# A change to a kernel

A Trainium2 kernel in raw Bass. Each change is traced through the code before it is run; then its result is given, and at the end why.

## The inputs

From the reference program:

~~~python
D_MODEL = 1024
BATCH = 1
SEQ = 512
DEPTH = 2
HEAD_DIM = 64
ATTN_HEADS = 8
ATTN_KV_HEADS = 2
ATTN_GROUP = ATTN_HEADS // ATTN_KV_HEADS
WINDOW = 128
ATTN_BLOCK = 128
ROPE_THETA = 10000.0
RET_HEADS = 4
RET_DK = 64
RET_DV = 64
RET_CHUNK = 128
GLA_HEADS = 4
GLA_DK = 32
GLA_DV = 64
GLA_CHUNK = 64
GLA_GATE_RANK = 16
GLA_GATE_NORMALIZER = 16.0
EPS = 1e-6
ATTN_W = ATTN_HEADS * HEAD_DIM
RET_W = RET_HEADS * RET_DV
GLA_W = GLA_HEADS * GLA_DV
D_MIX = ATTN_W + RET_W + GLA_W
IN_SIZES = (
    ATTN_HEADS * HEAD_DIM, ATTN_KV_HEADS * HEAD_DIM, ATTN_KV_HEADS * HEAD_DIM, ATTN_W,
    RET_HEADS * RET_DK, RET_HEADS * RET_DK, RET_HEADS * RET_DV, RET_W,
    GLA_HEADS * GLA_DK, GLA_HEADS * GLA_DK, GLA_HEADS * GLA_DV, GLA_W,
    GLA_GATE_RANK,
)
D_IN = sum(IN_SIZES)
IN_SPLITS = [int(s) for s in np.cumsum(IN_SIZES)[:-1]]
Q_BLOCK = 128
LN_EPS = 1e-5
RMS_EPS = 1e-5
N_BUCKETS = 32
MAX_DISTANCE = 2048
N_BIAS_COLS = 16
A_HEADS = 4
A_QK = 64
A_V = 128
D_V = 64
def setup_inputs(seed=0):
    out = dict(first_inputs(seed))
    for name, value in second_inputs(seed + 1).items():
        if name != "x":
            out[name + "_2"] = value
    return out
def setup_inputs(seed=0):
    import zlib
    import numpy as np
    out = dict(_drawn_inputs(seed))
    spreads = {}
    factors = {'pre_norm_gain': 3.238,
     'post_norm_gain': 5.763,
     'attn_sinks': 8.0,
     'gla_gate_b': 8.0,
     'gla_norm_gain': 7.901,
     'ev_lambda_2': 3.077,
     'ev_subln_2': 8.0,
     'od_cmp_pe_2': 7.821,
     'od_q_norm_2': 8.0,
     'od_kv_norm_2': 8.0,
     'ffn_conv_b_2': 8.0}
    for name, (base, spread) in spreads.items():
        noise = np.random.default_rng([zlib.crc32(name.encode()), seed]).standard_normal(out[name].shape)
        drawn = base * np.exp(spread * noise) if base else spread * noise
        out[name] = jnp.asarray(drawn.astype(out[name].dtype))
    for name, factor in factors.items():
        out[name] = (out[name] * factor).astype(out[name].dtype)
    return out
~~~

## The kernel

This version passes the check below. Parts that the changes do not touch are left out, as marked.

~~~python
from contextlib import ExitStack
import numpy as np
import concourse.bass as bass
from concourse import mybir
F32 = mybir.dt.float32
F32R = mybir.dt.float32r
I32 = mybir.dt.int32
ACT = mybir.ActivationFunctionType
ALU = mybir.AluOpType
AX = mybir.AxisListType
P = 128
T = 512
# ... lines 13 to 15 left out
KD = D // P
# ... lines 17 to 24 left out
TILE = T * 4
HSPAN = 896
BUCKETS = 32
WIDEST = 1280
NTILES = 34
# ... lines 30 to 37 left out
VEC_LEN = int(VEC_AT[-1])
# ... lines 39 to 79 left out
class Side:
    def __init__(self):
        self.given, self.taken, self.last = {}, {}, None
        self.job = self.seg = self.turn = self.group = self.sq = self.step = 0
        self.emptied = {"act": 0, "dve": 0}
        self.first = self.depth = self.base = 0
    def signals(self, sem):
        self.given[id(sem)] = self.given.get(id(sem), 0) + 1
        self.last = (sem, self.given[id(sem)])
        return sem
    def after(self, sem, n=1):
        self.taken[id(sem)] = self.taken.get(id(sem), 0) + n
        return self.taken[id(sem)]
    def emptied_by(self, by):
        self.emptied[by] += 1
        self.job += 1
    def begins(self, depth, base=0):
        self.first, self.depth, self.base = self.job, depth, base
    def bank(self):
        return self.base + (self.job - 1 - self.first) % self.depth
def build(nc, io, cst, out, stop=None):
    ctx = ExitStack()
    with ctx:
        ends = {"end": -(-nc.sbuf_base // 32) * 32}
# ... lines 104 to 106 left out
        def split(name, tiles, offset):
            return nc.alloc_sbuf_tensor_at(name, [P, tiles, T], F32R, offset=offset)
        X = sb("X", [KD, T])
        H = sb("H", [KD, T])
        Z = sb("Z", [NTILES, T])
        BIAS = sb("BIAS", [8 * HSPAN])
        RING = sb("RING", [2 * SLOTS, 8, P])
        S = sb("S", [2, WIDEST])
        E = sb("E", [2, WIDEST])
        ends["end"] += 64
# ... lines 117 to 122 stand in the diff
        WLO = [nc.alloc_sbuf_tensor_at(f"WLO{i}", [P, 8, P], F32R, offset=ends["RING"] + (SLOTS + 2 * i + 1) * 2 * TILE)
               for i in range(2)]
        MROPE = sb("MROPE", [2, T])
        MATS = sb("MATS", [8, P])
        SMALL = sb("SMALL", [1000])
        VECTORS = [[(0, 8, io["c"].rearrange("o (k p) -> (o k) p", p=P)),
# ... lines 129 to 140 left out
        VEC = sb("VEC", [366])
        TINY = sb("TINY", [160])
        RS = sb("RS", [T])[:, :]
        PS = ctx.enter_context(nc.psum_tensor("PS", [P, 8, T], F32))
        SCR = nc.dram_tensor("bias_vectors", [16, VEC_LEN], F32, kind="Internal").ap()
        IDN, STACK, ROT32, ONES_D, ONES_64, ONES_128, ONES_384, ONES_256 = (MATS[:, i, :] for i in range(8))
        EPS6, EPS5, ONE = TINY[:, 0:1], TINY[:, 1:2], TINY[:, 2:3]
# ... lines 148 to 159 left out
        QG, KVG, SUBG = VEC[:, 120:123], VEC[:, 123:125], VEC[:, 125:126]
# ... lines 161 to 181 left out
        CAUSAL = SMALL[:, 0:512]
        KCT = SMALL[:, 512:574]
# ... lines 184 to 191 stand in the diff
        SQM2 = STAT[:, 2:5:2, :]
        MEAN_PS, MSQ_PS = PS[:, 4, :], PS[:, 5, :]
        RT = S[:, 1, 512:1024]
        NORM_SQ, NORM_RS = Z[:, 20:25, :], Z[:, 25:27, :]
        HALVES = [STAT[:, i, :] for i in range(4)]
# ... lines 197 to 207 left out
        HOT_CUTS = [(c, min(T, VEC_LEN - c)) for c in range(0, VEC_LEN, T)]
# ... lines 209 to 215 left out
        WSPLIT = ends["RING"] + SLOTS * 2 * TILE
# ... lines 217 to 223 left out
        ET_SLOTS = [spare(f"ETW{i}", WSPLIT + i * TILE, [4, P])[:, :, :] for i in range(8)] \
# ... lines 225 to 228 left out
        pe_step, act_step, dve_step = sem("pe_step"), sem("act_step"), sem("dve_step")
# ... lines 230 to 239 left out
        w_hi, w_split, w_used, hi_ready, lo_ready = (sem(n) for n in ("w_hi", "w_split", "w_used", "hi_ready", "lo_ready"))
        acc_ready, acc_free_act, acc_free_dve = sem("acc_ready"), sem("acc_free_act"), sem("acc_free_dve")
        at_scores, at_free, at_max, at_exp, at_probs, at_turned, at_turn_free, at_values, at_mixed = (
            sem(f"at_{n}") for n in ("scores", "free", "max", "exp", "probs", "turned", "turn_free", "values", "mixed"))
        sq_ready, sq_used, rstd_ready, normed = sem("sq_ready"), sem("sq_used"), sem("rstd_ready"), sem("normed")
# ... lines 245 to 256 left out
        def at(part, d0):
            return (d0,) + part[1:]
        def job(kind, chunks, src, dst, how="copy", by="act", m=P, **more):
            return dict(kind=kind, chunks=chunks, src=src, dst=dst, how=how, by=by, m=m, **more)
        def feat(w, c0, src, dst, m=P, nk=KD, **more):
            chunks = [[cols(w, c0, m, k0, min(8, nk - k0))] for k0 in range(0, nk, 8)]
            return job("F", chunks, src, dst, m=m, **more)
# ... lines 264 to 276 left out
        def turned_jobs(jobs):
            return followed(jobs, lambda j: dict(kind="V", chunks=[], of=j, by="act", how=j.get("late", "turned"),
                                                 to=j.get("to", j["dst"])))
        def turned_halves(jobs, cos, sin):
            return followed([dict(j, how="halves") for j in jobs],
                            lambda j: dict(kind="N", chunks=[], of=j, cos=cos, sin=sin, by="dve", how="turn"))
        def with_rope(jobs, rot, cos, sin):
# ... lines 284 to 289 stand in the diff
            if s in ("proj", "out", "odd_out"):
                return [H[:, k, :] for k in range(KD)]
            if s == "even_out":
                return [H[:, k, :] for k in range(6)]
            if s in ("even_in", "odd_in", "up", "store"):
                return [X[:, k, :] for k in range(KD)]
            return [z(CQ + k) for k in range(5)] if s == "odd_up" else []
# ... lines 297 to 310 left out
        def first_jobs(l):
# ... lines 312 to 321 left out
            jobs += [feat(w, 768 + 128 * i, src, z(AG + i), how="silu") for i in range(4)]
            jobs += [feat(w, 2048 + 128 * i, src, z(RG + i), how="silu") for i in range(2)]
            jobs += [feat(w, 2816 + 128 * i, src, z(GG + i), how="silu") for i in range(2)]
            return jobs
# ... lines 326 to 332 stand in the diff
            jobs = [feat(w, 128 * i, src, z(QA + i)) for i in range(4)]
            jobs += [feat(w, 512 + 128 * i, src, z(KA + i)) for i in range(4)]
            jobs += turned_jobs([feat(w, 1024 + 128 * i, src, z(VA + i)) for i in range(4)])
            for br in range(3):
                jobs += [feat(w, 1536 + 768 * br + 128 * i, src, z(BQ + 2 * br + i)) for i in range(2)]
# ... lines 338 to 341 left out
        def odd_jobs():
# ... lines 343 to 353 left out
            turned = dict(kind="R", chunks=[], of=stacked, rot=ROT32, cos=MROPE[:, 0, :], sin=MROPE[:, 1, :], by="dve")
            cq = [feat(w, 1304 + 128 * i, src, z(CQ + i), square=i) for i in range(3)]
            ckv = [feat(w, 1688 + 128 * i, src, z(CKV + i), square=3 + i) for i in range(2)]
            windows, normed = (dict(kind="N", chunks=[], of=j, by="dve", how=how) for j, how in ((cv, "windows"), (ckv[1], "norms")))
            sums = [dict(kind="Q", chunks=[], by="act", how="rstd", first=a, n=n, ones=ones)
# ... lines 359 to 406 left out
        def unit(groups, turns, values, dst, scale, joint=False, diff=False, gates=None, late=False):
            c, side, at = 0, any(g["side"] for g in groups), 0
# ... lines 409 to 421 left out
        def group(q, k, n, bias, side=False):
# ... lines 423 to 443 left out
        def even_units():
            got = []
            for h0 in (0, 2):
                for b in UNIT_BLOCKS:
                    n = (b + 1) * B
                    bias = back(BFULL4[:, h0:h0 + 2, :], b * B + 127, n)
                    groups = [group([[half(QA + 2 * m + h0 // 2, h, b * B, B)] for h in range(2)],
                                    [[half(KA + 2 * m + h0 // 2, h, 0, n)] for h in range(2)], n, bias) for m in range(2)]
                    turns = fours([(a, kb * B, B) for kb in range(b + 1) for a in range(2)])
                    values = [(a, ztok(VA + h0 + a, kb, 0, P)) for kb in range(b + 1) for a in range(2)]
                    got.append(unit(groups, turns, values, H[:, h0:h0 + 2, b * B:b * B + B], 64 ** -0.5, diff=True))
            for t in range(2):
                for b in UNIT_BLOCKS:
                    groups, turns, values, c = [], [], [], 0
# ... lines 458 to 470 left out
        def odd_units():
            got = []
            for t in range(4):
                g = t // 2
                for b in UNIT_BLOCKS:
# ... lines 476 to 480 left out
                    bias = back(BFULL8[:, 2 * t:2 * t + 2, :], B * b + 511, n)
                    groups += [group(q, [[Z[r, kt + (g + a) % 2, 0:n]] for a, r in enumerate(rows)], n, bias) for kt in (SK, WK)]
                    values = [(a, VC[:, g, :]) for a in range(2)]
                    turns = []
# ... lines 485 to 492 left out
            for t in range(4):
                for b in UNIT_BLOCKS:
                    n = (b + 1) * B
                    r0 = [32 * ((2 * t + a) % 4) for a in range(2)]
                    q = [[half(QN + t, a, b * B, B), Z[r0[a]:r0[a] + 32, QR + t // 2, b * B:b * B + B]] for a in range(2)]
                    k = [[half(KN + t, a, 0, n), Z[r0[a]:r0[a] + 32, KR, 0:n]] for a in range(2)]
                    bias = back(CAUSAL, b * B + 127, n).unsqueeze(1).broadcast_to([P, 2, n])
                    turns = fours([(a, kb * B, B) for kb in range(b + 1) for a in range(2)])
# ... lines 501 to 508 stand in the diff
            for u in UNITS["even_mix"] + UNITS["odd_mix"]:
                u["n"], n_unit = n_unit, n_unit + 1
# ... lines 511 to 516 left out
                    seen.append(n_free)
                n_max += u["side"] + 1 if not u["joint"] else 1
                n_exp += len(u["softmaxes"])
# ... lines 520 to 533 stand in the diff
        else:
            stages += [("store", 0)]
        def jobs_of(s, l):
            plans = {"mix": lambda: mod_steps(l), "proj": lambda: first_jobs(l),
                     "out": lambda: out_jobs(io["w_out"][l], 8, "copy"), "even_in": even_jobs,
                     "even_out": lambda: out_jobs(io["ev_w_out_2"][0], 6, "res"),
                     "odd_in": odd_jobs, "odd_up": mla_jobs,
                     "odd_out": lambda: out_jobs(io["od_w_out_2"][0], 8, "res"),
                     "up": lambda: up_jobs(l), "down": lambda: down_jobs(l)}
# ... lines 543 to 555 stand in the diff
            return sum(KD - 2 for t, _ in stages[:stages.index((s, l))] if t in TAILS + ("mod",))
        def reused(base, k):
            return base + max(1, k - 2)
# ... lines 559 to 585 left out
        def _(pool):
# ... lines 587 to 610 left out
        def _(sp):
# ... lines 612 to 652 left out
        def _(pe):
            me = Side()
            mm = nc.tensor.matmul
# ... lines 656 to 665 left out
            def done(ins):
# ... lines 667 to 673 left out
            def products(bank, i2, i, k, last, src):
                hi, lo = src(k)
# ... lines 676 to 678 left out
            def first_two(jobs, n, lag, at_step, also):
                banks, at = [begin(j["by"]) for j in jobs], at_split[0]
# ... lines 681 to 713 left out
            def linear(jobs, n_inputs, tail=None, meet=None, lag=LAG, at_step=None, also=None):
# ... lines 715 to 718 left out
                for j in jobs:
# ... lines 720 to 741 left out
                    elif j["kind"] == "F":
                        k, total = 0, sum(parts[0][2] for parts in j["chunks"])
                        for parts in j["chunks"]:
                            nk, i2 = parts[0][2], at_split[0] % 2
# ... lines 746 to 763 left out
                    elif j["kind"] == "G":
                        w, nk = slot(j["chunks"][0])
# ... lines 766 to 772 left out
                    elif j["kind"] == "C":
                        if j["kv"] == 0 and j["h"] == 0:
                            pe.wait_ge(cmp_ready, me.after(cmp_ready))
                        for a, parts in enumerate(j["chunks"]):
                            w, nk = slot(parts)
# ... lines 778 to 780 left out
                    elif j["kv"] == 0:
                        w, nk = slot(j["chunks"][0])
                        for i in range(2):
                            ins = mm(bank[:, 0:62], w[:, i, :], H1[:, i, :], start=(i == 0), stop=(i == 1))
                    else:
                        w, nk = slot(j["chunks"][0])
# ... lines 787 to 796 left out
            def attention(units):
# ... lines 798 to 806 left out
                def turn(u, i):
                    if i == 0:
                        pe.wait_ge(at_probs, u["probs"])
                    at = u["turn"] + i
                    if at:
                        pe.wait_ge(at_turn_free, at)
                    buf = SE[u["n"] % 4]
                    for x, (a, c, w) in enumerate(u["turns"][i]):
                        c += a * u["width"]
                        ins = nc.tensor.transpose(PS[0:w, 6, x * B:x * B + B], buf[:, c:c + w], IDN)
                    ins.then_inc(at_turned, 1)
                def values(u):
# ... lines 819 to 825 stand in the diff
                        for i, ((b, v), probs) in enumerate(zip(u["values"], blocks)):
                            if a is not None and b != a:
                                continue
                            out = PS[:, 7, b * B:b * B + B] if u["diff"] else PS[64 * b:64 * b + 64, 7, 0:B]
# ... lines 830 to 835 stand in the diff
                    groups = units[i + 1]["groups"] if i + 1 < n else []
                    for x in range(max(len(turns), len(groups))):
                        if x < len(turns):
                            turn(units[i - 3], x)
                        if x < len(groups):
# ... lines 841 to 846 stand in the diff
                    u = todo[i]
                    if n0 + i:
                        pe.wait_ge(swa_free, n0 + i)
                    for a in range(2):
                        mm(PS[:, a, 0:u["n"]], u["q"][a], u["k"][a], start=True, stop=True).then_inc(swa_scores, 1)
                def turn(i):
# ... lines 853 to 1029 left out
            def gla_head_sums(squares, l):
                pe.wait_ge(mod_added, group_count(l, len(GROUPS[l]) - 1))
                for i in range(2):
                    pe.wait_ge(sq_ready, squares + i + 1)
                    mm(PS[:, 6 + i, :], ONES_64, GLA_SQ[:, i, :], start=True, stop=True).then_inc(gla_sums, 1)
            def mixers(l):
# ... lines 1036 to 1038 left out
                for _ in range(MIX_SLOTS):
                    next(window)
                    next(state)
# ... lines 1042 to 1048 stand in the diff
                if s == "mod":
                    pe.wait_ge(first_in, C_IN)
                    bank = begin("act")
                    done(nc.tensor.transpose(bank[:, 0:56], VROWS[0:56, 0:P], IDN[0:56, 0:56]))
# ... lines 1053 to 1124 left out
        def _(act):
# ... lines 1126 to 1129 left out
            def take():
                me.emptied_by("act")
                act.wait_ge(acc_ready, me.job)
                return PS[:, me.bank(), :]
            def square(dst, src, k, used):
                if k >= 2:
                    act.wait_ge(*used)
                fn(dst, src, ACT.Square).then_inc(me.signals(sq_ready), 1)
            def rstd(dst, src, eps):
                fn(dst, src, ACT.Ln, bias=eps).then_inc(me.signals(act_step), 1)
                act.wait_ge(*me.last)
                fn(dst, dst, ACT.Exp, scale=-0.5).then_inc(me.signals(rstd_ready), 1)
            def shifted(tiles, bias, split=True):
                for k, t in enumerate(tiles):
                    act.wait_ge(normed, me.after(normed))
                    fn(HI[:, k, :] if split else t, t, ACT.Identity, bias=bias(k), scale=1.0).then_inc(me.signals(hi_ready), 1)
# ... lines 1146 to 1156 stand in the diff
                                            ap=[[1, P], [VEC_LEN, view.shape[1]], [1, view.shape[2]]])) \
                    .then_inc(bias_in, 16)
            n_bias, n_hi, at_split, chunks = [0], [0], [0], split_chunks()
            def weights(upto):
                while n_hi[0] < min(upto, len(chunks)):
                    raw, landed, _, _ = chunks[n_hi[0]]
# ... lines 1163 to 1165 left out
                    fn(WHI[n_hi[0] % 2][:, 0:raw.shape[1], :], raw, ACT.Copy).then_inc(w_hi, 1)
# ... lines 1167 to 1172 left out
            def linear(jobs, l, tail=None, late=None, hold=False, early=False):
                n, upto = 0, at_split[0] + sum(len(j["chunks"]) for j in jobs if j["kind"] == "F") if hold else len(chunks)
                weights(at_split[0] + 1)
                for i, j in enumerate(jobs):
# ... lines 1177 to 1210 left out
                    elif how == "halves":
                        if n_halves[0] >= 4:
                            act.wait_ge(halves_used, n_halves[0] - 3)
                        to = HALVES[n_halves[0] % 4]
# ... lines 1215 to 1252 left out
                    elif how == "vc":
                        fn(VC, bank[0:31, 0:128].rearrange("p (g d) -> p g d", g=2), ACT.Copy) \
                            .then_inc(me.signals(acc_free_act), 1)
                    elif how == "conv":
                        fn(GPAD[:, n % 2, 2:T + 2], bank, ACT.Copy).then_inc(me.signals(acc_free_act), 1)
                        n += 1
                weights(min(at_split[0] + 2, upto))
                if tail is not None and jobs[0]["how"] == "res":
                    act.wait_ge(mean_kept, me.after(mean_kept))
                    fn(MEAN2, MEAN, ACT.Square).then_inc(me.signals(mean_sq), 1)
# ... lines 1263 to 1268 left out
            def attention(units):
                def exp(u, i):
                    if i == 0:
                        act.wait_ge(at_max, u["maxima"])
                    a, c, w, at = u["softmaxes"][i]
                    c += a * u["width"]
                    x = SE[u["n"] % 4][:, c:c + w]
# ... lines 1276 to 1297 stand in the diff
                        if x < len(exps):
# ... lines 1299 to 1304 stand in the diff
                def exps(i):
                    n = todo[i]["n"] + 1
                    act.wait_ge(swa_max, n0 + i + 1)
                    for a in range(2):
                        at = 2 * (i % 3) + a
                        fn(pair_e(i % 3, a, n), PAIR_S[:, i % 3, a, 0:n], ACT.Exp, bias=NMAX[:, at:at + 1], scale=1.0,
                            accum_out=DEN[:, at:at + 1]).then_inc(me.signals(swa_exp), 1)
# ... lines 1312 to 1316 left out
                def mixed(i):
                    t, b = todo[i]["t"], todo[i]["b"]
                    act.wait_ge(swa_values, 2 * (n0 + i + 1))
                    fn(H[:, t, b * B:b * B + B], PS[:, 5, 0:B], ACT.Copy).then_inc(me.signals(swa_mixed), 1)
                def normalise(i):
                    n, r = todo[i]["n"], i % 3
                    act.wait_ge(swa_recip, n0 + i + 1)
                    for a in range(2):
                        e = pair_e(r, a, n)
                        fn(e, e, ACT.Copy, scale=RDEN[:, 2 * r + a:2 * r + a + 1]).then_inc(me.signals(swa_probs), 1)
# ... lines 1327 to 1418 left out
            def ret_squares():
                for t in range(2):
                    act.wait_ge(*me.last)
                    fn(RET_SQ[:, t, :], H[:, 4 + t, :], ACT.Square).then_inc(me.signals(sq_ready), 1)
            def ret_rstd():
                for t in range(2):
                    fn(RET_RS[:, t, :], take(), ACT.Ln, bias=EPS6).then_inc(me.signals(acc_free_act), 1)
                act.wait_ge(*me.last)
                fn(RET_RS, RET_RS, ACT.Exp, scale=-0.5).then_inc(me.signals(rstd_ready), 1)
            def gla_rstd(l):
                act.wait_ge(*me.last)
                act.preload_act_table(ACT.Ln)
                for t in range(2):
                    fn(GLA_SQ[:, t, :], H[:, 6 + t, :], ACT.Square).then_inc(me.signals(sq_ready), 1)
                act.wait_ge(gla_sums, 2 * (l + 1))
# ... lines 1434 to 1459 stand in the diff
                    hankel(BFULL8, 0, 0, 0)
                if s == "mod":
                    for c0, n, src in VECTORS[0]:
# ... lines 1463 to 1472 left out
                    fn(VEC[:, 0:56], bank[:, 0:56], ACT.Copy).then_inc(me.signals(acc_free_act), 1)
# ... lines 1474 to 1500 left out
                if s == "prenorm":
                    for k in range(KD):
                        act.wait_ge(normed, me.after(normed))
# ... lines 1504 to 1512 left out
                elif s == "store":
                    shifted(inputs_of(s), lambda k: LNB[:, 3, k:k + 1], False)
                    for k in range(KD):
                        me.emptied_by("act")
                        act.wait_ge(acc_ready, me.job)
                        fn(XIN[:, :, k * P:k * P + P], PS[:, k % 4, :].rearrange("p (b f) -> p b f", b=NB), ACT.Copy) \
                            .then_inc(me.signals(row_ready), 1)
                elif s != "mod":
                    if s == "proj":
# ... lines 1522 to 1527 stand in the diff
                           (HEADS_OF[s, l], n_lows) if (s, l) in HEADS_OF else None, s in HOLDS, s in HOLDS + ("odd_in",))
                    n_lows += len(inputs_of(s))
                if s == "even_in":
                    act.wait_ge(side_dve, me.after(side_dve))
                    act.wait_ge(*me.last)
                    fn(LTMP[:, 2:4], LTMP[:, 0:2], ACT.Exp).then_inc(me.signals(side_act), 1)
# ... lines 1534 to 1539 left out
        def _(dve):
            me = Side()
            tt, ts, stt = nc.vector.tensor_tensor, nc.vector.tensor_scalar, nc.vector.scalar_tensor_tensor
            def take():
                me.emptied_by("dve")
                dve.wait_ge(acc_ready, me.job)
                return PS[:, me.bank(), :]
# ... lines 1547 to 1572 left out
            def turned_by_halves(j):
                d, to = j["of"]["dst"], HALVES[n_halves[0] % 4]
# ... lines 1575 to 1577 left out
                tt(to, to, j["sin"], ALU.mult).then_inc(me.signals(dve_step), 1)
                tt(d, d, j["cos"], ALU.mult).then_inc(me.signals(dve_step), 1)
                dve.wait_ge(*me.last)
                if "swapped" in j["of"]:
                    for a in range(2):
                        r, o = slice(64 * a, 64 * a + 64), slice(64 - 64 * a, 128 - 64 * a)
                        tt(j["of"]["swapped"][o, :], d[r, :], to[r, :], ALU.add).then_inc(me.signals(dve_step), 1)
                    dve.wait_ge(*me.last)
                tt(d, d, to, ALU.add).then_inc(me.signals(halves_used), 1)
            n_halves = [0]
            def squared(n, squares):
                dve.wait_ge(sq_ready, squares + n)
# ... lines 1590 to 1594 left out
                    dve.sem_inc(sum_ready, 1)
            def rstd_known():
                dve.wait_ge(rstd_ready, me.after(rstd_ready))
# ... lines 1598 to 1607 stand in the diff
                for k in range(KD + 1):
                    if k < KD:
                        if k >= N_CENTRED:
                            centred(k)
                        dve.wait_ge(*me.last)
                        stt(X[:, k, :], X[:, k, :], LNG[:, n, k:k + 1], RS, ALU.mult, ALU.mult) \
                            .then_inc(me.signals(normed), 1)
# ... lines 1615 to 1617 left out
            def weights(upto):
                while n_lo[0] < min(upto, len(chunks)):
                    raw, i2 = chunks[n_lo[0]][0], n_lo[0] % 2
                    nk = raw.shape[1]
                    n_lo[0] += 1
                    dve.wait_ge(w_hi, n_lo[0])
                    tt(WLO[i2][:, 0:nk, :], raw, WHI[i2][:, 0:nk, :], ALU.subtract).then_inc(me.signals(w_split), 1)
# ... lines 1625 to 1673 left out
            def attention(units):
# ... lines 1675 to 1701 left out
                def normalise(u):
# ... lines 1703 to 1716 left out
                    if u["diff"]:
# ... lines 1718 to 1722 left out
                        for a in range(2):
                            e0, e1 = (buf[:, a * u["width"] + m * w:a * u["width"] + m * w + w] for m in range(2))
                            stt(e0, e0, rden[:, 2 * a:2 * a + 1], e1, ALU.mult, ALU.add).then_inc(me.signals(at_probs), 1)
                        return
# ... lines 1727 to 1738 stand in the diff
                def scaled(i):
                    u, r = todo[i], i % 3
# ... lines 1741 to 1760 left out
            def state_lane(l):
# ... lines 1762 to 1915 left out
                for t in range(2):
# ... lines 1917 to 1919 left out
                    tt(H[:, 6 + t, :], H[:, 6 + t, :], z(GG + t), ALU.mult).then_inc(me.signals(normed), 1)
# ... lines 1921 to 1923 left out
            def mixers(l):
                window, state = swa_lane(l), state_lane(l)
                next(state)
                for _ in range(MIX_SLOTS):
                    next(window)
                    next(state)
# ... lines 1930 to 1942 stand in the diff
                nc.vector.tensor_copy(z(29), z(22).bitcast(I32)).then_inc(me.signals(dve_step), 1)
                for n in range(2):
                    r, c, turns = z(23 + 3 * n), z(24 + 3 * n), z(25 + 3 * n)
# ... lines 1946 to 1948 left out
                    ts(turns, r, float(1 / (2 * np.pi)), whole, ALU.mult, ALU.add).then_inc(me.signals(dve_step), 1)
                    dve.wait_ge(*me.last)
                    ts(turns, turns, whole, None, ALU.subtract).then_inc(me.signals(dve_step), 1)
                    for part in parts:
                        dve.wait_ge(*me.last)
                        stt(r, turns, -part, r, ALU.mult, ALU.add).then_inc(me.signals(dve_step), 1)
                    dve.wait_ge(*me.last)
                    ts(r, r, 3.1415925, -3.1415925, ALU.min, ALU.max).then_inc(me.signals(dve_step), 1)
                    dve.wait_ge(*me.last)
                    stt(c, r, -1.0, r, ALU.mult, ALU.min) \
                        .then_inc(me.signals(dve_step), 1)
# ... lines 1960 to 1966 stand in the diff
                    nc.vector.memset(SEL, 0.0).then_inc(me.signals(dve_step), 1)
                    dve.wait_ge(*me.last)
# ... lines 1969 to 1972 left out
                    nc.vector.memset(EPS5, 1e-5).then_inc(me.signals(dve_step), 1)
# ... lines 1974 to 1976 left out
                    for k in range(KD):
                        bank = take()
                        nc.vector.tensor_copy(X[:, k, :], bank).then_inc(me.signals(acc_free_dve), 1)
                        if k >= 2:
                            dve.wait_ge(sq_ready, k)
# ... lines 1982 to 2029 left out
                else:
# ... lines 2031 to 2035 left out
                    if s == "proj":
                        nc.vector.memset(z(GAT), 1.0).then_inc(me.signals(gates_open), 1)
                        for k in range(KD + 1):
                            if k < KD:
                                dve.wait_ge(*me.last)
                                stt(H[:, k, :], X[:, k, :], GA[:, k:k + 1], RS, ALU.mult, ALU.mult) \
                                    .then_inc(me.signals(normed), 1)
# ... lines 2043 to 2046 left out
                    elif s == "even_in":
                        dve.wait_ge(*me.last)
                        tt(GB, MOD[1][:, 16:24], POSTG[:, 1, :], ALU.mult).then_inc(me.signals(dve_step), 1)
                        for k in range(KD + 1):
                            if k < KD:
                                dve.wait_ge(*me.last)
                                stt(z(k), z(k), GB[:, k:k + 1], RS, ALU.mult, ALU.mult).then_inc(me.signals(dve_step), 1)
                                dve.wait_ge(*me.last)
                                tt(X[:, k, :], X[:, k, :], z(k), ALU.add).then_inc(me.signals(normed), 1)
                            if k:
# ... lines 2057 to 2062 stand in the diff
                    linear(jobs_of(s, l), l, squares_before(s, l) if s in TAILS else None, s in HOLDS)
                    if s not in TAILS + HOLDS:
                        weights(at_split[0] + 2)
# ... lines 2066 to 2069 left out
                    elif s in TAILS:
# ... lines 2071 to 2077 left out
                        tt(RS, MSQ_PS, MEAN2, ALU.subtract).then_inc(me.signals(var_ready), 1)
# ... lines 2079 to 2105 left out
def kernel(**inputs):
# ... lines 2107 to 2110 left out
    for name in _INS:
        a = np.ascontiguousarray(inputs[name])
        arrays["in_" + name] = a
        io[name] = nc.dram_tensor("in_" + name, a.shape, mybir.dt.from_np(a.dtype), kind="ExternalInput").ap()
# ... lines 2115 to 2121 left out
~~~

## The check

Each version is built for the chip and then run in the instruction-level simulator with its race detector on. The run must end, and the outputs must be finite and agree with the reference within bounds. A version can fail by a data race, a semaphore race, a deadlock, NaN or inf, wrong values, a read of memory that it has not written, or a refusal by the build. The simulator fills memory that was never written with NaN and refuses most reads of bytes that still belong to an earlier tile.

## Change 1, to the kernel above

~~~diff
--- before.py
+++ after.py
@@ -117,6 +117,7 @@
         ET = sb("ET", [2, WIDEST // B, B])
         HI = split("HI", 8, ends["E"] + 2 * TILE)
         LO = split("LO", 8, ends["H"])
+        HI_MIXED = split("HI_MIXED", 8, ends["Z"])
         HIDDEN = split("HIDDEN", 2 * NF, ends["Z"])
         WHI = [nc.alloc_sbuf_tensor_at(f"WHI{i}", [P, 8, P], F32R, offset=ends["RING"] + (SLOTS + 2 * i) * 2 * TILE)
                for i in range(2)]
@@ -184,8 +185,7 @@
         VC = SMALL[0:31, 576:704].rearrange("p (g d) -> p g d", g=2)
         H1 = SMALL[:, 704:828].rearrange("p (h c) -> p h c", h=2)
         GATES = SMALL[:, 860:956]
-        SQ4 = S.rearrange("p a t -> p (a t)")[:, 0:2048].rearrange("p (a t) -> p a t", a=4)
-        RS4 = ET.rearrange("p a b q -> p (a b q)")[:, 0:2048].rearrange("p (a t) -> p a t", a=4)
+        SQ4, RS4 = Z[:, 8:12, :], Z[:, 30:34, :]
         STAT = S.rearrange("p a t -> p (a t)").rearrange("p (a t) -> p a t", a=5)
         SQS, XSUM, SQSUM, MEAN2 = STAT[:, 0:2, :], STAT[:, 2, :], STAT[:, 3, :], STAT[:, 4, :]
         MEAN = STAT[:, 3, :]
@@ -284,6 +284,8 @@
             return followed(jobs, lambda j: dict(kind="R", chunks=[], of=j, rot=rot, cos=cos, sin=sin, by="dve"))
         def src(k):
             return HI[:, k, :], LO[:, k, :]
+        def mixed_src(k):
+            return HI_MIXED[:, k, :], LO[:, k, :]
         def hidden(k):
             return HIDDEN[:, k, :], HIDDEN[:, NF + k, :]
         def inputs_of(s):
@@ -326,7 +328,7 @@
         def out_jobs(w, nk, how):
             if how == "copy":
                 return [feat(w, 128 * n, src, z(n), nk=nk, n=n) for n in range(KD)]
-            return [feat(w, 128 * n, src, X[:, n, :], nk=nk, how="res", by="dve", n=n) for n in range(KD)]
+            return [feat(w, 128 * n, mixed_src, X[:, n, :], nk=nk, how="res", by="dve", n=n) for n in range(KD)]
         QA, KA, VA, BQ, BK, BV = 0, 4, 8, 12, 18, 24
         def even_jobs():
             w = io["ev_w_in_2"][0]
@@ -501,8 +503,15 @@
                     values = [(a, ztok(MV + t, kb, 64 * a, 64)) for kb in range(b + 1) for a in range(2)]
                     got.append(unit([group(q, k, n, bias)], turns, values, H[:, 4 + t, b * B:b * B + B], 96 ** -0.5))
             return got
+        SUMS_AT = 11
+        LOWS_AT = {True: {17: (0, 1, 2, 3, 4)},
+                   False: {22: (0,), 23: (1,), 24: (2,), 25: (3,), 28: (4,), 32: (5,), 33: (6,)}}
+        HIGHS_AT = {True: {18: (0, 1), 19: (2, 3), 20: (4,)},
+                    False: {21: (0,), 22: (1,), 23: (2,), 24: (3,), 26: (4,), 30: (5,), 34: (6,)}}
         UNITS = {"even_mix": even_units(), "odd_mix": odd_units()}
-        OWNER = []
+        OWNER, TURN_BANK = [], []
+        def turns_collected(at):
+            return max((n + 1 for n in range(at) if TURN_BANK[n] == TURN_BANK[at]), default=0)
         def count_units():
             n_unit = n_score = n_free = n_max = n_exp = n_prob = n_value = 0
             mains, sides = [], []
@@ -520,14 +529,17 @@
                 n_prob += len(u["softmaxes"]) if not u["diff"] else 4
                 n_value += 2
                 u["maxima"], u["exps"], u["probs"], u["done"] = n_max, n_exp, n_prob, n_value
-                u["turn"] = len(OWNER)
+                u["turn"], u["ring"] = len(TURN_BANK), len(OWNER)
                 OWNER.extend([u] * len(u["turns"]))
-                u["turned"] = len(OWNER)
+                TURN_BANK.extend([6] * len(u["turns"]))
+                u["turned"] = len(TURN_BANK)
+                if u["n"] == SUMS_AT:
+                    TURN_BANK.extend([6] * 4)
         count_units()
         stages = [("mod", 0)]
         for l in range(LAYERS):
             stages += [(s, l) for s in ("prenorm", "proj", "mix", "out")][0 if l else 1:]
-        stages += [("even_in", 0), ("even_mix", 0), ("even_sub", 0), ("even_out", 0), ("up", 0), ("down", 0),
+        stages += [("even_in", 0), ("even_mix", 0), ("even_out", 0), ("up", 0), ("down", 0),
                    ("odd_in", 0), ("odd_up", 0), ("odd_mix", 0), ("odd_out", 0), ("up", 1), ("down", 1)]
         if stop:
             stages = stages[:stages.index(stop) + 1]
@@ -543,13 +555,13 @@
             return plans[s]() if s in plans else []
         N_HI = sum(len(inputs_of(s)) for s, _ in stages if s != "store")
         LINEAR = ("proj", "out", "even_in", "even_out", "up", "down", "odd_in", "odd_up", "odd_out")
-        BANKS = {"mod": len(VECTORS) + KD + len(HOT_CUTS), "mix": 4, "even_sub": 4}
+        BANKS = {"mod": len(VECTORS) + KD + len(HOT_CUTS), "mix": 4}
         HEADS_OF = {("up", 0): 0, ("odd_in", 0): 1, ("up", 1): 2, ("store", 0): 3}
         TAILS = ("out", "even_out", "down", "odd_out")
         HOLDS = ("proj", "even_in", "odd_up")
         N_CENTRED, LAG = 4, 3
         def squares_before(s, l):
-            n = {"mod": KD, "mix": 4, "even_sub": 4, "odd_in": 5}
+            n = {"mod": KD, "mix": 4, "even_mix": 4, "odd_in": 5}
             return sum(KD if t in TAILS or (t, m) == ("prenorm", 1) else n.get(t, 0)
                        for t, m in stages[:stages.index((s, l))])
         def used_before(s, l):
@@ -819,7 +831,7 @@
                     pe.wait_ge(at_turn_free, u["turned"])
                     if u["n"]:
                         pe.wait_ge(at_mixed, u["n"])
-                    blocks = [(ET_SLOTS[(u["turn"] + i) % 10][0:w, x, :]) for i, four in enumerate(u["turns"])
+                    blocks = [(ET_SLOTS[(u["ring"] + i) % 10][0:w, x, :]) for i, four in enumerate(u["turns"])
                               for x, (a, c, w) in enumerate(four)]
                     last = len(blocks) - 2
                     for a in range(2) if u["diff"] else [None]:
@@ -830,6 +842,12 @@
                             ins = mm(out, v, probs, start=(i < 2), stop=(i >= last))
                             if i >= last:
                                 ins.then_inc(at_values, 1)
+                def sums(u):
+                    for k in range(4):
+                        at = u["turned"] + k
+                        pe.wait_ge(at_turn_free, turns_collected(at))
+                        pe.wait_ge(sq_ready, n_sq + k + 1)
+                        mm(PS[:, TURN_BANK[at], :], ONES_128, SQ4[:, k, :], start=True, stop=True).then_inc(at_turned, 1)
                 n = len(units)
                 for i in range(-1, n + 4):
                     turns = range(len(units[i - 3]["turns"])) if 0 <= i - 3 < n else []
@@ -841,6 +859,8 @@
                             scores(units[i + 1], groups[x])
                     if 0 <= i - 4 < n:
                         values(units[i - 4])
+                    if 0 <= i - 3 < n and units[i - 3]["n"] == SUMS_AT:
+                        sums(units[i - 3])
             def swa_lane(l):
                 todo, n0 = swa_pairs(), 16 * l
                 def scores(i):
@@ -1042,7 +1062,7 @@
                 for _ in state:
                     pass
             for n_met, (s, l) in enumerate(stages, 1):
-                me.begins(*((1, 7) if s == "mix" else (2, 6) if s == "mod" else (4 if s in LINEAR or s == "even_sub" else 2,)))
+                me.begins(*((1, 7) if s == "mix" else (2, 6) if s == "mod" else (4 if s in LINEAR else 2,)))
                 n_sq = squares_before(s, l)
                 if s == "mix" and l == 0:
                     pe.wait_ge(const_in, N_CONST[0])
@@ -1146,11 +1166,11 @@
             def shifted_late(k, n, lows):
                 act.wait_ge(lo_ready, lows + k + 1)
                 fn(X[:, k, :], X[:, k, :], ACT.Identity, bias=LNB[:, n, k:k + 1], scale=1.0).then_inc(me.signals(x_shifted), 1)
-            def inputs(tiles, added=False, first=0):
+            def inputs(tiles, added=False, first=0, to=HI):
                 for k, t in enumerate(tiles, first):
                     if added:
                         act.wait_ge(normed, me.after(normed))
-                    fn(HI[:, k, :], t, ACT.Copy).then_inc(me.signals(hi_ready), 1)
+                    fn(to[:, k, :], t, ACT.Copy).then_inc(me.signals(hi_ready), 1)
             def hankel(view, vec, c0, start):
                 n_bias[0] += 1
                 act.dma_start(view, bass.AP(tensor=SCR.tensor, offset=c0 * VEC_LEN + int(VEC_AT[vec]) + start,
@@ -1276,22 +1296,38 @@
                     fn(x, x, ACT.Exp, bias=UNIT_MAX[u["n"] % 2][:, at:at + 1], scale=1.0,
                         accum_out=UNIT_DEN[u["n"] % 3][:, at:at + 1]).then_inc(at_exp, 1)
                 def collect(u, i):
-                    four, at = u["turns"][i], u["turn"] + i
+                    four, at, ring = u["turns"][i], u["turn"] + i, u["ring"] + i
                     w = four[0][2]
                     act.wait_ge(at_turned, at + 1)
-                    if at >= 10:
-                        act.wait_ge(at_values, OWNER[at - 10]["done"])
-                    fn(ET_SLOTS[at % 10][0:w, 0:len(four), :],
+                    if ring >= 10:
+                        act.wait_ge(at_values, OWNER[ring - 10]["done"])
+                    fn(ET_SLOTS[ring % 10][0:w, 0:len(four), :],
                         PS[0:w, 6, 0:len(four) * B].rearrange("p (x q) -> p x q", x=len(four)), ACT.Copy) \
                         .then_inc(at_turn_free, 1)
                 def mixed(u):
                     act.wait_ge(at_values, u["done"])
                     out = PS[:, 7, 0:2 * B].rearrange("p (a q) -> p a q", a=2) if u["diff"] else PS[:, 7, 0:B]
                     fn(u["dst"], out, ACT.Copy).then_inc(me.signals(at_mixed), 1)
-                n = len(units)
+                def squares():
+                    act.wait_ge(*me.last)
+                    for k in range(4):
+                        fn(SQ4[:, k, :], H[:, k, :], ACT.Square).then_inc(me.signals(sq_ready), 1)
+                def head_rstd(u):
+                    for k in range(4):
+                        at = u["turned"] + k
+                        act.wait_ge(at_turned, at + 1)
+                        fn(RS4[:, k, :], PS[:, TURN_BANK[at], :], ACT.Ln, bias=EPS5).then_inc(at_turn_free, 1)
+                    act.wait_ge(at_turn_free, u["turned"] + 4)
+                    fn(RS4, RS4, ACT.Exp, scale=-0.5).then_inc(me.signals(rstd_ready), 1)
+                def high(k):
+                    act.wait_ge(*me.last)
+                    inputs([H[:, k, :]], even and k < 4, k, HI_MIXED)
+                n, even = len(units), units is UNITS["even_mix"]
                 for i in range(n + 5):
                     if 0 <= i - 5 < n:
                         mixed(units[i - 5])
+                    if even and i == 13:
+                        squares()
                     exps = range(len(units[i - 1]["softmaxes"])) if 0 <= i - 1 < n else []
                     turns = range(len(units[i - 3]["turns"])) if 0 <= i - 3 < n else []
                     for x in range(max(len(exps), len(turns))):
@@ -1299,6 +1335,10 @@
                             exp(units[i - 1], x)
                         if x < len(turns):
                             collect(units[i - 3], x)
+                    if even and i - 3 == SUMS_AT:
+                        head_rstd(units[i - 3])
+                    for k in HIGHS_AT[even].get(i, ()):
+                        high(k)
                 weights(at_split[0] + 2)
             def swa_lane(l):
                 todo, n0 = swa_pairs(), 16 * l
@@ -1434,26 +1474,15 @@
                 fn(GLA_RS, PS[:, 6:8, :], ACT.Ln, bias=EPS6).then_inc(me.signals(act_step), 1)
                 act.wait_ge(*me.last)
                 fn(GLA_RS, GLA_RS, ACT.Exp, scale=-0.5).then_inc(me.signals(rstd_ready), 1)
-            def head_squares(tiles, eps):
-                for i, t in enumerate(tiles):
-                    if i < 2:
-                        act.wait_ge(*me.last)
-                    fn(SQ4[:, i, :], t, ACT.Square).then_inc(me.signals(sq_ready), 1)
-                act.preload_act_table(ACT.Ln)
-                for i in range(len(tiles)):
-                    fn(RS4[:, i, :], take(), ACT.Ln, bias=eps).then_inc(me.signals(acc_free_act), 1)
-                act.wait_ge(*me.last)
-                both = RS4[:, 0:len(tiles), :]
-                fn(both, both, ACT.Exp, scale=-0.5).then_inc(me.signals(rstd_ready), 1)
             n_lows = 0
             for n_met, (s, l) in enumerate(stages, 1):
-                me.begins(*((1, 7) if s == "mix" else (2, 6) if s == "mod" else (4 if s in LINEAR or s == "even_sub" else 2,)))
+                me.begins(*((1, 7) if s == "mix" else (2, 6) if s == "mod" else (4 if s in LINEAR else 2,)))
                 if s == "even_in":
                     hankel(BFULL4, 0, 0, 511 - 127)
                     hankel(BWIN, 1, 4, 0)
                     hankel(BD4, 2, 8, 0)
                     hankel(BD16, 3, 12, 0)
-                if s == "even_sub":
+                if s == "even_out":
                     act.dma_start(MROPE[:, :, :], cst["mla_rope"]).then_inc(bias_in, 16)
                     act.dma_start(CAUSAL, cst["causal"]).then_inc(bias_in, 16)
                 if s == "odd_up":
@@ -1522,6 +1551,8 @@
                         shifted(inputs_of(s), lambda k: MOD[l][:, k:k + 1])
                     elif (s, l) in HEADS_OF:
                         shifted(inputs_of(s), lambda k: LNB[:, HEADS_OF[s, l], k:k + 1])
+                    elif s in ("even_out", "odd_out"):
+                        inputs(inputs_of(s)[-1:], False, len(inputs_of(s)) - 1, HI_MIXED)
                     elif s != "out":
                         inputs(inputs_of(s), s == "even_in")
                     linear(jobs_of(s, l), l, used_before(s, l) if s in TAILS else None,
@@ -1598,10 +1629,10 @@
             def centred(k):
                 dve.wait_ge(*me.last)
                 tt(X[:, k, :], X[:, k, :], MEAN, ALU.subtract).then_inc(me.signals(dve_step), 1)
-            def low(k, t, bias):
+            def low(k, t, bias, hi=HI):
                 dve.wait_ge(hi_ready, me.after(hi_ready))
                 if bias is None:
-                    tt(LO[:, k, :], t, HI[:, k, :], ALU.subtract).then_inc(me.signals(lo_ready), 1)
+                    tt(LO[:, k, :], t, hi[:, k, :], ALU.subtract).then_inc(me.signals(lo_ready), 1)
                 else:
                     stt(LO[:, k, :], t, bias, HI[:, k, :], ALU.add, ALU.subtract).then_inc(me.signals(lo_ready), 1)
             def normalised(n):
@@ -1727,12 +1758,21 @@
                     for a, c, w, at in u["softmaxes"]:
                         c += a * u["width"]
                         ts(buf[:, c:c + w], buf[:, c:c + w], rden[:, at:at + 1], None, ALU.mult).then_inc(me.signals(at_probs), 1)
-                n, every = len(units), UNITS["even_mix"] + UNITS["odd_mix"]
+                def head_scaled():
+                    rstd_known()
+                    dve.wait_ge(*me.last)
+                    for k in range(4):
+                        stt(H[:, k, :], H[:, k, :], SUBG, RS4[:, k, :], ALU.mult, ALU.mult).then_inc(me.signals(normed), 1)
+                n, every, even = len(units), UNITS["even_mix"] + UNITS["odd_mix"], units is UNITS["even_mix"]
                 for i in range(n + 2):
                     if i < n:
                         scaled(units[i])
                     if i >= 2:
                         normalise(units[i - 2])
+                    if even and i == 16:
+                        head_scaled()
+                    for k in LOWS_AT[even].get(i, ()):
+                        low(k, H[:, k, :], None, HI_MIXED)
                 weights(at_split[0] + 2)
             def swa_lane(l):
                 todo, n0 = swa_pairs(), 16 * l
@@ -1930,13 +1970,6 @@
                     next(window)
                 for _ in state:
                     pass
-            def head_scaled(tiles, gain):
-                for _ in tiles:
-                    me.emptied_by("act")
-                rstd_known()
-                dve.wait_ge(*me.last)
-                for n, t in enumerate(tiles):
-                    stt(t, t, gain, RS4[:, n, :], ALU.mult, ALU.mult).then_inc(me.signals(dve_step), 1)
             def angles():
                 whole, parts = 12582912.0, (6.28125, 0.0019350051879882812, 3.01991605e-7)
                 dve.wait_ge(*me.last)
@@ -1960,7 +1993,7 @@
                     dve.wait_ge(*me.last)
                     ts(c, c, float(np.pi / 2), None, ALU.add).then_inc(me.signals(side_dve if n else dve_step), 1)
             for n_met, (s, l) in enumerate(stages, 1):
-                me.begins(*((1, 7) if s == "mix" else (2, 6) if s == "mod" else (4 if s in LINEAR or s == "even_sub" else 2,)))
+                me.begins(*((1, 7) if s == "mix" else (2, 6) if s == "mod" else (4 if s in LINEAR else 2,)))
                 if s == "mod":
                     me.emptied_by("act")
                     nc.vector.memset(ONE, 1.0).then_inc(me.signals(dve_step), 1)
@@ -2057,6 +2090,8 @@
                                 low(k - 1, X[:, k - 1, :], None)
                     elif (s, l) in HEADS_OF:
                         normalised(HEADS_OF[s, l])
+                    elif s in ("even_out", "odd_out"):
+                        low(len(inputs_of(s)) - 1, inputs_of(s)[-1], None, HI_MIXED)
                     elif s != "out":
                         for k, t in enumerate(inputs_of(s)):
                             low(k, t, None)
~~~

### Trace

1. Hunks in order.
 - HI_MIXED, 8 F32R tiles, is laid at `ends["Z"]` (Z tiles 0-7).
 - SQ4 moves to Z 8-11 and RS4 to Z 30-33.
 - `mixed_src` feeds the "res" jobs.
 - Tables SUMS_AT, LOWS_AT, HIGHS_AT and TURN_BANK appear. `u["turn"]` now counts bank-6 uses and `u["ring"]` counts ET slots.
 - Stage even_sub goes, with its entries in BANKS, `squares_before` and `begins`.
 - PE gains `sums`. ACT gains `squares`, `head_rstd` and `high`. DVE gains `head_scaled` and in-loop `low`.
 - The MROPE and CAUSAL loads move to the start of even_out.
 - even_out and odd_out convert only their last tile.

2. Unit numbers. The even loops give h0 in (0,2) times the blocks, then t in 0..1 times the blocks. With T=512 and B=128 (four blocks) that is 16 units: 0-7 write H[0:4]; 8-15 are taken as H[4] and H[5], their dst line being left out. Odd has 16 + 16 units; MLA writes H[4+t].

3. Is H[0:4] complete at `squares()`? ACT at i=13 first runs `mixed(units[8])`. `mixed(units[7])` ran at i=12. Then `act.wait_ge(*me.last)` waits for unit 8's at_mixed, a later ACT instruction on a strict FIFO, and PE's `values` had already waited on at_mixed for unit 7. The four tiles are settled.

4. Does SQ4 in Z 8-11 hit live data? VA is 8-11. Its readers are the values of units 0-7, and `mixed(7)` waited `at_values, u["done"]`. Units 8-15 use BQ, BK and BV, tiles 12-29, on the printed indices. RS4 in 30-33 lies past BV's 24-29. The last two of the ten ET slots are defined on a left-out line and cannot be placed.

5. Bank 6 and its counts. Let unit 11 end at `turned`=R. TURN_BANK gets four more entries, R..R+3.
 - PE reaches i=14: turns of unit 11, scores of 15, values of 10, then sums.
 - For k=0, `turns_collected(R)` finds n=R-1 and returns R, so the wait is at_turn_free >= R: all of unit 11 has been collected. It also waits sq_ready >= n_sq+1.
 - For k=1 the wait is R+1, which ACT gives by the Ln on sum 0; k=3 waits R+3.
 - Unit 12 has turn=R+4, and `turn` waits at_turn_free >= R+4, after the last Ln. No bank conflict arises.
 - Each sum is one 512-column fp32 output, exactly one 2 KiB bank, with start=True.
 - `ring` keeps the ET slots free of the four extra entries: `OWNER[ring - 10]` and `ET_SLOTS[(u["ring"] + i) % 10]` agree on both engines.

6. Can PE and ACT block each other at i=14? ACT order: mixed(9), exps of 13, collects of 11, head_rstd. mixed(9) needs values(9), issued by PE at i=13. The exps of 13 need DVE scaled(13), fed by scores issued at PE i=12. The collects need turns of 11, which need probs of 11 from DVE i=13 and exps from ACT i=12. PE's values(10) needs at_mixed 10, given by mixed(9) at the start of ACT i=14. Every edge points backward. head_rstd's Exp waits at_turn_free >= R+4, its own four Lns, which closes that read-after-write.

7. DVE i=16: normalise(14), then `rstd_known()`, given by ACT i=14. The four stt's increment normed. ACT `high(0..3)` at i=18 and 19 waits normed, since `even and k < 4`. DVE i=17: normalise(15), then lows 0-4, needing ACT i=18..20. ACT there needs only collects 15 (probs already issued) and mixed 13-15. No cycle.

8. LO sits at `ends["H"]`, so low(k) writes over H[k]; is another reader left? SQ4 took its copy before rstd, and high(k) is the event low waits on. For k=4, units 8-11 write H[4] and mixed(11) is at i=16, before high(4) at i=20. ACT order is 0,1,2,3,4 then 5 in even_out; DVE counts hi_ready in the same order. The last tile H[5] has `inputs(..., False, ...)` with no wait of its own; mixed(15) at i=20 precedes high(4), whose `me.last` is that very at_mixed. Ordered.

9. Odd schedule. H[0:4] ends at mixed(15), i=20; highs 0-3 are at 21-24. H[4] ends at 24 (high 26), H[5] at 28 (high 30), H[6] at 32 (high 34).
 - Lows: DVE 22 needs ACT 21, which needs exps of 20 and turns of 18, hence probs 18 from DVE 20. DVE 28 needs ACT 26; DVE 32 needs ACT 30.
 - The tightest: low(6) at DVE i=33 needs ACT i=34, which collects unit 31, whose probs come from normalise(31) earlier in DVE i=33. ACT has no exps at 34. It closes.

10. H[7] in odd_out is read after mixed(31) with no printed wait between, only the weight copies. The earlier form also issued that read without a printed wait. The end-of-stage lines, where `n_met` would be used, are left out, so whatever orders this cannot be confirmed.

11. HI_MIXED against Z. Even: tiles 0-3 are QA and 4-7 KA, read only by scores of units 0-7; ACT has waited on values of unit 13 before high(0), and matmuls complete in program order, as the Trainium skill's TensorE page states. Odd: high(0) comes after unit 16's values, so every reader among the first 16 units is done; whether MLA tensors (QN, QR, KN, KR, MV) lie in tiles 0-7 is decided by left-out constants. Afterwards `up` writes HIDDEN over Z, but its inputs follow the norm of all the res outputs, hence every read of HI_MIXED.

12. Removed even_sub: four PE jobs, four ACT `take`s and four DVE `emptied_by` leave together, and BANKS drops its 4. `squares_before` keeps 4, now under even_mix, so later sq_ready targets agree. even_out's first bank writes follow PE's wait on probs of unit 15, after DVE's score reads. The moved DMAs follow ACT's end of attention, the same point as before.

13. Legality: ACT and DVE read and write SBUF and PSUM in fp32, and sums takes fp32 SBUF operands. ACT Copy into F32R matches the old HI.

14. Weighing: no printed line gives a fault. The riskiest access is HI_MIXED over Z tiles in odd_mix, whose timing (first write at i=21, just past the sixteenth unit) fits a chosen layout. For even, the line `act.wait_ge(at_values, u["done"])` closes it. A pass is forecast, with a data race over an unseen Z tile or H[7] as the remaining risk.

Verdict before the run: it passes the check (chance of passing: 75 in 100).

### Result

The version passed the check. It also gave the right result on a Trainium2 chip.

## Why change 1 passed

A near version deadlocked:

~~~text
DeadlockException: Deadlock detected!
simulate(): machine quiescent with 24 timeline(s) still parked — deadlock:
  core 0 I-12260: parked on SemWait { wait: SyncWait { sync_type: semaphore, id: 158, ant_name: Some("at_values"), wait_mode: sem_ge_imm, wait_value: Some(24), wait_reg: None }, receive_overhead_ns: 8 }
  core 0 I-15430: parked on SemWait { wait: SyncWait { sync_type: semaphore, id: 154, ant_name: Some("at_exp"), wait_mode: sem_ge_imm, wait_value: Some(48), wait_reg: None }, receive_overhead_ns: 7 }
[cut]
~~~

From that version to this one:

~~~diff
--- before.py
+++ after.py
@@ -530,10 +530,9 @@
                 n_value += 2
                 u["maxima"], u["exps"], u["probs"], u["done"] = n_max, n_exp, n_prob, n_value
-                u["turn"] = len(OWNER)
+                u["turn"], u["ring"] = len(TURN_BANK), len(OWNER)
                 OWNER.extend([u] * len(u["turns"]))
                 TURN_BANK.extend([6] * len(u["turns"]))
-                u["turned"] = len(OWNER)
+                u["turned"] = len(TURN_BANK)
                 if u["n"] == SUMS_AT:
-                    OWNER.extend([u] * 4)
                     TURN_BANK.extend([6] * 4)
         count_units()
@@ -833,5 +832,5 @@
                     if u["n"]:
                         pe.wait_ge(at_mixed, u["n"])
-                    blocks = [(ET_SLOTS[(u["turn"] + i) % 10][0:w, x, :]) for i, four in enumerate(u["turns"])
+                    blocks = [(ET_SLOTS[(u["ring"] + i) % 10][0:w, x, :]) for i, four in enumerate(u["turns"])
                               for x, (a, c, w) in enumerate(four)]
                     last = len(blocks) - 2
@@ -1298,10 +1297,10 @@
                         accum_out=UNIT_DEN[u["n"] % 3][:, at:at + 1]).then_inc(at_exp, 1)
                 def collect(u, i):
-                    four, at = u["turns"][i], u["turn"] + i
+                    four, at, ring = u["turns"][i], u["turn"] + i, u["ring"] + i
                     w = four[0][2]
                     act.wait_ge(at_turned, at + 1)
-                    if at >= 10:
-                        act.wait_ge(at_values, OWNER[at - 10]["done"])
-                    fn(ET_SLOTS[at % 10][0:w, 0:len(four), :],
+                    if ring >= 10:
+                        act.wait_ge(at_values, OWNER[ring - 10]["done"])
+                    fn(ET_SLOTS[ring % 10][0:w, 0:len(four), :],
                         PS[0:w, 6, 0:len(four) * B].rearrange("p (x q) -> p x q", x=len(four)), ACT.Copy) \
                         .then_inc(at_turn_free, 1)
~~~

The place most easily broken is the numbering of the transposed blocks. The four head sums pass through PSUM bank 6, so they must count in `at_turned` and `at_turn_free`; they take no `ET_SLOTS` entry. The passing version keeps two counts: `u["turn"], u["ring"] = len(TURN_BANK), len(OWNER)`. Only `TURN_BANK.extend([6] * 4)` grows at `SUMS_AT`, so `OWNER[ring - 10]` is the real last user of the slot.

The near version also ran `OWNER.extend([u] * 4)` and indexed slots by `u["turn"]`. Four phantom entries of unit 11 then took ring places, so collects after the sums met unit 11's entries up to four blocks early. Each unit adds 2 to `n_value`, so unit 11's `done` is 24, the value in the parked `at_values` wait. `mixed` of unit 11 waits for the same value, but ACT reaches it only after the collects of unit 12, so the parked wait is likely ACT in `collect` for unit 12. PE issues all turns of unit 12 before `values` of unit 11, and each further turn waits `at_turn_free` from the collect before it: a cycle whenever the waiting collect is not the last of unit 12 (the turn counts of units 11 and 12 stand on left-out lines). The `at_exp` 48 wait is likely DVE starving behind ACT. The message names neither engine.

The deciding rule comes from the code: a collect that is followed by another turn of its unit must not wait for values that PE issues after that turn.

The trace in hindsight. The forecast was right. Step 5 came nearest: "`ring` keeps the ET slots free of the four extra entries". It checked that both engines use the same slot, not that the collect's `at_values` wait can be met. Step 6 listed what the collects of unit 11 need but left out `OWNER[ring - 10]["done"]`, and no step tested the collects of unit 12, where the near version likely stopped. The recounted trips, bank-6 targets and odd schedule agree with the code. Steps 2, 4, 8, 10 and 11 rested partly on left-out lines: the block list, the last two ET slots, the H[4] and H[5] destinations, the order before H[7], and the odd Z tiles. The pass settles those doubts for this run.

To carry over. When work is slipped into a shared PSUM bank's turn order, check that it advances only the counters of resources it really uses. Then test every look-back wait of the next unit against the order in which the other engine issues turns and values.
